# A change to a kernel

A Trainium2 kernel in raw Bass. Each change is traced through the code before it is run; then its result is given, and at the end why.

## The inputs

From the reference program:

~~~python
D_MODEL = 1024
BATCH = 1
SEQ = 512
DEPTH = 1
H_A = 8
DQK_A = D_MODEL // 16
DV_A = D_MODEL // 8
QK_A = H_A * DQK_A
V_A = H_A * DV_A
CHUNK = 64
CONV_K = 4
H_B = 8
HD_B = D_MODEL // 8
W_B = H_B * HD_B
QBLK = 128
D_FF = 4 * D_MODEL
EPS = 1e-6
IN_SIZES = (QK_A, QK_A, V_A, V_A, H_A, H_A, W_B, W_B, W_B, D_MODEL, D_MODEL)
IN_COLS = sum(IN_SIZES)
N_MIXERS = 2
RMS_EPS = 1e-6
GN_EPS = 1e-6
NEG_INF = -1e30
NSA_HEADS = 16
NSA_HEAD_DIM = 64
NSA_KV_GROUPS = 4
NSA_Q_PER_GROUP = NSA_HEADS // NSA_KV_GROUPS
NSA_WIDTH = NSA_HEADS * NSA_HEAD_DIM
NSA_KV_WIDTH = NSA_KV_GROUPS * NSA_HEAD_DIM
CMP_BLOCK = 32
CMP_STRIDE = 16
CMP_HIDDEN = 256
SLC_BLOCK = 64
SLC_TOPN = 16
SLC_Q_BLOCK = 32
WIN_SIZE = 512
WIN_Q_BLOCK = 128
FORCED_SCORE = 1e3
NSA_PROJ = NSA_WIDTH + 6 * NSA_KV_WIDTH + 3 * NSA_HEADS + 3 * NSA_WIDTH
REL_BUCKETS = 32
REL_MAX_DIST = 128
RET_HEADS = 4
RET_QK_DIM = 256
RET_V_DIM = 512
RET_QK_WIDTH = RET_HEADS * RET_QK_DIM
RET_CHUNK = 128
def setup_inputs(seed=0):
    out = dict(first_inputs(seed))
    for name, value in second_inputs(seed + 1).items():
        if name != "x":
            out[name + "_2"] = value
    return out
def setup_inputs(seed=0):
    import zlib
    import numpy as np
    out = dict(_drawn_inputs(seed))
    spreads = {}
    factors = {'b_gate': 8.0, 'sb_q_norm_g': 3.121, 'sb_k_norm_g': 2.911, 'nsa_cmp_k_pos_2': 2.681}
    for name, (base, spread) in spreads.items():
        noise = np.random.default_rng([zlib.crc32(name.encode()), seed]).standard_normal(out[name].shape)
        drawn = base * np.exp(spread * noise) if base else spread * noise
        out[name] = __import__('jax').numpy.asarray(drawn.astype(out[name].dtype))
    for name, factor in factors.items():
        out[name] = (out[name] * factor).astype(out[name].dtype)
    return out
~~~

## The kernel

This version passes the check below. Parts that the changes do not touch are left out, as marked.

~~~python
from contextlib import ExitStack
import numpy as np
import concourse.bass as bass
from concourse import mybir
ALU = mybir.AluOpType
ACT = mybir.ActivationFunctionType
AX_X = mybir.AxisListType.X
F32 = mybir.dt.float32
F32R = mybir.dt.float32r
P = 128
S = 512
D = 1024
TB = S // P
KT = D // P
SLAB = 256
WIDE = 512
HALF_K = KT // 2
HALF_S = S // 2
M1, M2, M6, M5, M7, M3, M4 = range(7)
PRODUCTS = 7
EPS = 1e-6
# ... lines 22 to 26 left out
HN = 16
DH = 64
GN = 4
NCMP = 31
CPAD = 32
# ... lines 32 to 37 left out
NQ, NKC, NVC, NKS, NVS, NKW, NVW, NG, NZ = 0, 1024, 1280, 1536, 1792, 2048, 2304, 2560, 2608
# ... lines 39 to 44 left out
V_MIX, V_MLP, V_PRE, V_MNORM, V_CONV, V_BGATE, V_POSK, V_POSV, V_QN, V_KN, V_ROWS = (
    0, 8, 16, 24, 32, 64, 80, 96, 112, 113, 114)
# ... lines 47 to 76 left out
        self.eng, self.sem, self.n, self.shift = eng, sem, 0, 0
    def link(self, ins):
        ins.then_inc(self.sem, 1)
        self.n += 1
        self.eng.wait_ge(self.sem, self.n + self.shift)
def program(nc, a, out):
    with ExitStack() as ctx:
        def sem(name):
            return ctx.enter_context(nc.semaphore(name))
        base = -(-nc.sbuf_base // 64) * 64
        top = [base]
        def sb(name, shape, dt=F32, at=None):
            size = int(np.prod(shape[1:])) * 4
            if at is None:
                at = top[0]
                top[0] += -(-size // 32) * 32
                assert top[0] <= nc.sbuf_usable_end, (name, top[0])
            return nc.alloc_sbuf_tensor_at(name, shape, dt, offset=at)
        x_sb = sb("x_sb", [P, TB, D])
        act_hi = sb("act_hi", [P, KT, S], F32R)
        act_lo = sb("act_lo", [P, KT, S], F32R)
        w_raw = [sb(f"w_raw{i}", [P, KT, SLAB]) for i in range(2)]
        w_hi = [sb(f"w_hi{i}", [P, KT, SLAB], F32R) for i in range(2)]
        w_lo = [sb(f"w_lo{i}", [P, KT, SLAB], F32R) for i in range(2)]
        arena = top[0]
        K16 = 16384
        top[0] += 6 * K16
        xn = [sb(f"xn{b}", [P, D], at=arena + 2 * K16 + 4096 * b if b < 3
                 else arena + 5 * K16) for b in range(TB)]
# ... lines 106 to 134 left out
        mix2_parts = [sb(f"mix2_{part}", [P, HALF_K, HALF_S], F32R, at=arena + 5 * K16 + 4096 * (1 + e))
                      for e, part in enumerate(("hi", "lo"))]
        prod1 = sb("prod1", [P, 2, WIDE], at=arena + 5 * K16 + 12288)
# ... lines 138 to 145 stand in the diff
        o_w = [sb(f"o_w{i}", [P, 2, 256], at=arena + 3 * K16 + 8192 * i) for i in range(2)]
        k_hi = [sb(f"k_hi{i}", [P, S], F32R, at=arena + 3 * K16 + (10240, 14336)[i]) for i in range(2)]
# ... lines 148 to 157 left out
        v_diag = sb("v_diag", [P, GN, 4, DH], at=arena + 4 * K16 + 4096)
# ... lines 159 to 170 left out
        ssq = sb("ssq", [P, 4, TB])
        rstd = sb("rstd", [P, 4, TB])
# ... lines 173 to 182 left out
        w2v = sb("w2v", [P, 2, DH], at=arena + 5 * K16 + 8704)
        hid_v = sb("hid_v", [P, 2, GN, 4, CPAD], at=arena + 5 * K16 + 10240)
# ... lines 185 to 200 left out
        ps_g = ctx.enter_context(nc.psum_tensor("ps_g", [P, 2, 512], F32))
        ps_z = ctx.enter_context(nc.psum_tensor("ps_z", [P, 1536], F32))
        ps_t = ctx.enter_context(nc.psum_tensor("ps_t", [P, 1536], F32))
        ident = cst[:, C_ID:C_ID + P]
# ... lines 205 to 213 left out
        raw_landed = [sem(f"raw_landed{i}") for i in range(2)]
        hi_done = sem("hi_done")
        lo_done = sem("lo_done")
        tile_ready = sem("tile_ready")
        half_done = sem("half_done")
# ... lines 219 to 226 left out
        sq_done = sem("sq_done")
        var_ready = sem("var_ready")
        std_ready = sem("std_ready")
        xn_ready = sem("xn_ready")
        norm_done = sem("norm_done")
        norm_hi = sem("norm_hi")
        norm_lo = sem("norm_lo")
# ... lines 234 to 244 left out
        prod_added = sem("prod_added")
# ... lines 246 to 277 left out
        b_sfx = sem("b_sfx")
        b_min = sem("b_min")
# ... lines 280 to 285 stand in the diff
        bias_out = sem("bias_out")
        w1_in = sem("w1_in")
        cmp_ready = sem("cmp_ready")
        hid_mm = sem("hid_mm")
        hid_ready = sem("hid_ready")
        hid_pad = sem("hid_pad")
        kvc_mm = sem("kvc_mm")
        kvc_ready = sem("kvc_ready")
# ... lines 294 to 319 left out
        W, NW = a["w_in"], a["nsa_w_in"]
        slabs = []
        def add(kind, mat, col0, n, row0=0, w=SLAB):
            first = len(slabs)
            for i in range(n):
                slabs.append((mat, row0, col0 + i * w, w, kind, i, None))
            return first
        def add_wide(kind, mat, col0, n, row0=0):
            first = len(slabs)
            for i in range(n):
                for half in range(2):
                    slabs.append((mat, row0 + half * HALF_K * P, col0 + i * WIDE, WIDE, kind, i, half))
            return first
        N_QA = add("conv", W, QA, 4)
        N_IF = add("if", W, IF, 1, w=P)
# ... lines 335 to 340 left out
        N_WO = add_wide("wo", a["w_out"], 0, 2)
        N_MLP = len(slabs)
        for quarter in range(4):
# ... lines 344 to 357 stand in the diff
        N_ZW = add_wide("zw", NW, NZ + 8 * SLAB, 2)
        N_NO = add_wide("no", a["nsa_w_out"], 0, 2)
        N_ALL = len(slabs)
        MLP_SLABS = 4 + PRODUCTS
        SB_CUT = 4
# ... lines 363 to 369 stand in the diff
            return slabs[n][3] // P if slabs[n][4] in FEATURE else TB
        def k_half(n):
            return slabs[n][6]
        def take(kind, bank=None):
            if bank is None:
                bank = (taken[0] + taken[1]) % 2
# ... lines 376 to 400 left out
        tile_of[N_ALL] = len(kinds)
        raw_of, raw_before, raw_turn, raw_turns, last = {}, {}, {}, [0, 0], [None, None]
        for n in range(N_ALL):
            if slabs[n][4] == "down":
                if slabs[n][5] == M7:
                    raw_of[n] = raw_of[n - M7 - 2]
                    last[raw_of[n]] = n
# ... lines 408 to 414 stand in the diff
            act_count.append(act_count[-1] + BY_ACT.get(kind, 0))
# ... lines 416 to 419 left out
        for h in range(HB):
            BC_ROWS[4 + h] = h
            for e in range(2):
                f = HB * e + h
# ... lines 424 to 430 stand in the diff
            g = bank_of[t]
            return ps_g[:, g, :] if g < 2 else ps_z[:, (g - 2) * 512:(g - 1) * 512]
        def free(t):
            return tile_free[bank_of[t]]
        def wait_tile_free(eng, t):
            eng.wait_ge(free(t), turn_of[t] + 1)
        def wait_bank(pe, t):
            if turn_of[t]:
                pe.wait_ge(free(t), turn_of[t])
        def wait_slab_used(eng, n):
            if slabs[n][4] == "down":
                eng.wait_ge(prod_done, 2 * (PRODUCTS * slabs[n][1] + slabs[n][5] + 1))
            elif k_half(n) == 0:
                eng.wait_ge(half_done, half_of[n] + 1)
# ... lines 445 to 460 left out
        def slab_view(buf, n):
            if k_half(n) is None and slabs[n][4] != "down":
                return buf[:, :, 0:slabs[n][3]]
            return buf[:].rearrange("p k n -> p (k n)").rearrange("p (k n) -> p k n", n=WIDE)
        def split_hi(act, n):
            if n >= N_ALL:
                return
            b = n % 2
            wait_raw(act, n)
            if n >= 2:
                wait_slab_used(act, n - 2)
            nc.scalar.activation(slab_view(w_hi[b], n), slab_view(raw(n), n), ACT.Copy).then_inc(hi_done, 1)
        def split_lo(dve, n):
            if n >= N_ALL:
                return
            b = n % 2
            dve.wait_ge(hi_done, n + 1)
            nc.vector.tensor_tensor(slab_view(w_lo[b], n), slab_view(raw(n), n),
                                    slab_view(w_hi[b], n).bitcast(F32), ALU.subtract).then_inc(lo_done, 1)
        def mm_tile(pe, n, i, hi=act_hi, lo=act_lo, ks=range(KT), activation_ready=None):
# ... lines 481 to 501 left out
        def mm_half(pe, n, i, first_tile=None, hi=act_hi, lo=act_lo, activation_ready=None):
# ... lines 503 to 507 left out
            wh, wl = slab_view(w_hi[b], n), slab_view(w_lo[b], n)
# ... lines 509 to 518 left out
            elif i == TB - 1:
                mm.then_inc(half_done, 1)
        def mm_slab(pe, n, first_tile=None, hi=act_hi, lo=act_lo, activation_ready=None):
            for i in range(tiles_of(n)):
                if k_half(n) is None:
                    mm_tile(pe, n, i, hi, lo, activation_ready=activation_ready)
                else:
                    mm_half(pe, n, i, first_tile, hi, lo, activation_ready=activation_ready)
        def feature_bank(n, k):
            if k < 2:
# ... lines 529 to 535 stand in the diff
                    mm = nc.tensor.transpose(feature_bank(n, k)[:, b * P:(b + 1) * P],
                                             src(b)[:, k * P:(k + 1) * P], ident)
                    if b == TB - 1:
                        mm.then_inc(tile_ready if k < 2 else norm_done, 1)
            for j in range(TB - 1):
                block_ready(j)
# ... lines 542 to 557 stand in the diff
                wait_bank(pe, t0 + k)
                for j in range(TB - 1):
                    turn(j, (k,))
            block_ready(TB - 1)
            turn(TB - 1, range(KT))
# ... lines 563 to 569 stand in the diff
        def tile_done(eng, t):
# ... lines 571 to 575 left out
        def act_feature_tile(act, n, k, which, gain):
# ... lines 577 to 583 stand in the diff
        def dve_feature_tile(dve, n, k, which, gain):
            t = norm_tile_of[n] + k
# ... lines 586 to 592 stand in the diff
            else:
                ins = nc.vector.scalar_tensor_tensor(act_lo[:, k, :], src, col(gain, k), hi, ALU.mult,
                                                     ALU.subtract)
            ins.then_inc(free(t) if k < 2 else norm_lo, 1)
        def act_evacuate(act, n, i):
            kind, s = slabs[n][4], slabs[n][5]
            t = tile_of[n] + i
            g, done = (bank_of[t] if k_half(n) is None else i) % 2, free(t)
# ... lines 601 to 609 left out
            if kind in ("va", "vb"):
                dst = v_a if kind == "va" else v_b
# ... lines 612 to 624 left out
            elif kind == "up":
# ... lines 626 to 630 left out
                nc.scalar.copy(up_parts[j][0][:, k, cols], up_raw[j][:, k, cols]).then_inc(ev_act, 1)
            elif kind == "nq":
                half = f // 2 % 2
                for e in range(2):
                    dst = qn[64 * half:64 * half + 64, 4 * (f // 4) + (2 * f + e) % 4, :]
                    ins = nc.scalar.mul(dst, ps_g[64 * e:64 * e + 64, g, :], DH ** -0.5)
                ins.then_inc(done, 1)
            elif kind in ("nkc", "nvc"):
                pair = pairk if kind == "nkc" else pairv
                for e in range(2):
                    src = ps_g[64 * e:64 * e + 64, g, :]
                    nc.scalar.copy(pair[0:64, 2 * i + e, :], src)
                    ins = nc.scalar.copy(pair[64:128, 2 * i + e, 0:S - 1], src[:, 1:S])
                ins.then_inc(done, 1)
# ... lines 645 to 653 stand in the diff
                after_act(act, t, -1)
                nc.scalar.activation(ev_t[:, g, :], bank(t), ACT.Square,
                                     accum_out=ssq_y[:, i, s:s + 1]).then_inc(ev_act, 1)
            elif kind == "zw":
# ... lines 658 to 661 left out
                nc.scalar.activation(ev_t[:, g, :], bank(t), ACT.Tanh, scale=0.5).then_inc(ev_act, 1)
# ... lines 663 to 665 left out
        def dve_evacuate(dve, order, n, i):
            kind, s = slabs[n][4], slabs[n][5]
            t = tile_of[n] + i
            g, done = (bank_of[t] if k_half(n) is None else i) % 2, free(t)
# ... lines 670 to 672 left out
            if kind == "conv":
# ... lines 674 to 678 left out
                for back in (1, 2, 3):
                    w = col(V_CONV, 8 * (3 - back) + f)
                    ins = nc.vector.scalar_tensor_tensor(y[:, back:S], ps[:, 0:S - back], w,
# ... lines 682 to 736 left out
            elif kind == "no":
                after_act(dve, t, 1)
                nc.vector.tensor_tensor(y2[:, i, cols], ps, gain_bc[:, cols], ALU.mult)\
                    .then_inc(done, 1)
# ... lines 741 to 750 left out
        def act_slab(act, n):
            split_hi(act, n + 1)
# ... lines 753 to 759 stand in the diff
            for p, (j0, j1) in enumerate(NORM_PARTS[which], parts_before(which)):
                for j in range(j0, j1):
                    block_there(j)
                    ins = nc.scalar.activation(xn[j][:], x_sb[:, j, :], ACT.Square,
                                               accum_out=ssq[:, which, j:j + 1])
                ins.then_inc(sq_done, 1)
                act.wait_ge(var_ready, p + 1)
                nc.scalar.activation(rstd[:, which, j0:j1], ssq[:, which, j0:j1],
                                     ACT.Sqrt).then_inc(std_ready, 1)
        def dve_rms(dve, order, which):
            parts, first = NORM_PARTS[which], parts_before(which)
            def mean_square(p):
                if p < len(parts):
                    dve.wait_ge(sq_done, first + p + 1)
                    v = ssq[:, which, parts[p][0]:parts[p][1]]
                    nc.vector.tensor_scalar(v, v, 1.0 / D, EPS, ALU.mult, ALU.add).then_inc(var_ready, 1)
            mean_square(0)
            for p, (j0, j1) in enumerate(parts):
                dve.wait_ge(std_ready, first + p + 1)
                r = rstd[:, which, j0:j1]
                order.link(nc.vector.reciprocal(r, r))
                for j in range(j0, j1):
                    nc.vector.tensor_scalar(xn[j][:], x_sb[:, j, :], rstd[:, which, j:j + 1], None,
# ... lines 783 to 788 stand in the diff
            return prod_count(q, p, i)
# ... lines 790 to 801 left out
        MIXED = ((mix1[:], (up_parts[0][0][:, :, HALF_S:S], up_parts[0][1][:, :, HALF_S:S])),
# ... lines 803 to 809 left out
        def _(sp):
            def load_slab(n):
                mat, row0, col0, w, _, _, kh = slabs[n]
# ... lines 813 to 818 stand in the diff
                    return
                parts = ((0, 0, 32), (32, HA, w - 32)) if n == N_IF else ((0, 0, w),)
                for at, skip, m in parts:
                    src = mat[row0:row0 + D, col0 + skip:col0 + skip + m]
                    sp.dma_start(w_raw[b][:, :, at:at + m], src.rearrange("(k p) n -> p k n", p=P))\
                        .then_inc(raw_landed[b], 16)
            x_rows = a["x"].rearrange("(b p) n -> p b n", p=P)
            for b in range(TB):
                sp.dma_start(x_sb[:, b, :], x_rows[:, b, :]).then_inc(x_in[b], 16)
            for name, (r0, k) in VEC_PARTS[:SYNC_VECS]:
                sp.dma_start(vec_rows[r0:r0 + k, :], a[name]).then_inc(vec_in, 16)
# ... lines 830 to 834 left out
            def load_down(q, i):
# ... lines 836 to 842 left out
                src = down_rows[:, q, i % 2, :, WIDE * (i // 2):WIDE * (i // 2 + 1)]
                sp.dma_start(down_raw[i][:], src).then_inc(down_in[i], 16)
            for q in range(4):
# ... lines 846 to 851 left out
                else:
# ... lines 853 to 856 left out
                    load_down(q, 3)
# ... lines 858 to 866 stand in the diff
                    for dst, name in ((w2k, "nsa_cmp_k_w2"), (w2v, "nsa_cmp_v_w2")):
                        sp.dma_start(dst[:], a[name].rearrange("(k p) n -> p k n", p=P))\
                            .then_inc(w1_in, 16)
                if n == N_NO:
                    sp.wait_ge(s_pv, 32)
                    sp.dma_start(gain_bc[:], a["post_gain"].partition_broadcast(P)).then_inc(gain_in, 16)
                load_slab(n)
            out_rows = out.rearrange("(b p) n -> p b n", p=P)
            for b in range(TB):
                sp.wait_ge(out_ready, b + 1)
                sp.dma_start(out_rows[:, b, :], xo[:, b, :]).then_inc(out_done, 16)
            sp.wait_ge(out_done, 16 * TB)
        @block.tensor
        def _(pe):
# ... lines 881 to 1011 left out
            for n in range(N_GB, N_GB + 4):
                mm_slab(pe, n)
            for n in range(N_WO, N_WO + 4):
# ... lines 1015 to 1021 stand in the diff
                hi, lo = down_operand(p)
                wh, wl = slab_view(w_hi[n % 2], n), slab_view(w_lo[n % 2], n)
                if p in (M1, M2):
                    for k in range(HALF_K):
# ... lines 1026 to 1032 stand in the diff
                        pe.wait_ge(prod_added, added(q - 1, M2, i))
                    elif p == M5 and q:
                        pe.wait_ge(prod_added, added(q - 1, M3, i))
                    elif p == M6:
                        pe.wait_ge(prod_copied, 2 * q + i + 1)
                    elif p == M7:
                        pe.wait_ge(prod_added, added(q, M6, i))
                    elif p == M3:
                        pe.wait_ge(prod_added, added(q, M5, i))
                    elif p == M4:
                        pe.wait_ge(prod_added, added(q, M7, i))
# ... lines 1044 to 1052 left out
                    mm.then_inc(prod_done, 1)
            for q in range(4):
# ... lines 1055 to 1069 stand in the diff
                    pe.wait_ge(w1_in, 64)
                    pe.wait_ge(b_out, HB)
                    pe.wait_ge(b_attn, HB)
                else:
                    pe.wait_ge(hid_ready, 1)
# ... lines 1075 to 1081 left out
            wait_tile_free(pe, tile_of[N_NG])
            for b in range(TB):
# ... lines 1084 to 1091 stand in the diff
                    mm = nc.tensor.matmul(ps_z[half:half + 64, g // 2 * NCMP:(g // 2 + 1) * NCMP],
                                          w2k[:, m, :], hid[:, m, g * NCMP:(g + 1) * NCMP],
# ... lines 1094 to 1100 stand in the diff
                    wait_tile_free(pe, end_tile(N_NQ + 3) - 1)
                    wait_tile_free(pe, end_tile(N_NQ + 3) - 2)
# ... lines 1103 to 1132 left out
            def scores(u):
                pe.wait_ge(s_q, u + 1)
                pe.wait_ge(s_k, u // 4 + 1)
                if u == 0:
                    pe.wait_ge(c_log, TB)
                    pe.wait_ge(c_out, TB - 1)
                else:
                    pe.wait_ge(s_max, u)
                for b in (3, 2, 0, 1):
                    at, w = ROWS_AT[b], ROWS_W[b]
                    if b == 1 and u >= 2:
                        pe.wait_ge(s_f, u - 1)
                    for j, keys in enumerate((k_hi, k_lo)):
# ... lines 1146 to 1174 stand in the diff
                          for blocks in ((0, 3), (1, 2))]
                for pair in zip(*halves):
# ... lines 1177 to 1230 left out
        def _(act):
# ... lines 1232 to 1337 left out
            def mixed_hi(q, s, ks):
# ... lines 1339 to 1343 left out
                src, dst = MIXED[s]
                nc.scalar.copy(dst[0][:, ks, :], src[:, ks, :]).then_inc(mix_hi[s], 1)
            def copy_product(q, i):
# ... lines 1347 to 1349 left out
                nc.scalar.copy(prod1[:, i, :], down_bank(M1, i)).then_inc(prod_copied, 1)
            for q in range(4):
                n = N_MLP + MLP_SLABS * q
                for f in range(8):
# ... lines 1354 to 1360 left out
                    act_evacuate(act, n + j, i)
                    if f > HALF_K:
# ... lines 1363 to 1369 stand in the diff
                            mixed_hi(q, s, slice(HALF_K - 1, HALF_K))
                        copy_product(q, 1)
# ... lines 1372 to 1380 stand in the diff
                    src, dst = ps_t[:, m * 512:m * 512 + GN * NCMP], hid[:, m, :]
                    if which:
                        src = src.rearrange("p (g c) -> p g c", c=NCMP).unsqueeze(2)\
                            .broadcast_to([P, GN, 4, NCMP])
# ... lines 1385 to 1401 stand in the diff
                if u >= 2:
# ... lines 1403 to 1405 left out
                nc.scalar.copy(q_parts[u % 2][half:half + 64, :],
                               qn[half:half + 64, 4 * (h // 8) + h % 4, :]).then_inc(s_q_hi, 1)
# ... lines 1408 to 1417 stand in the diff
                ins.then_inc(s_k_hi, 1)
            def exps(u):
                act.wait_ge(s_max, u + 1)
                for b in range(TB):
                    p = probs[u % 2][:, ROWS_AT[b]:ROWS_AT[b] + ROWS_W[b]]
                    ins = nc.scalar.activation(p, p, ACT.Exp, bias=rneg[:, u % 2, b:b + 1],
                                               accum_out=rsum[:, u % 2, b:b + 1])
                ins.then_inc(s_probs, 1)
            def cmp_exp(b):
# ... lines 1427 to 1438 stand in the diff
                    q_hi(1)
# ... lines 1440 to 1442 left out
                nc.scalar.copy(cpt[b % 2][:], ps_t[:, 512 * (b % 2):512 * (b % 2) + 512]
# ... lines 1444 to 1455 stand in the diff
                    act.wait_ge(s_pv, u)
                nc.scalar.copy(probs_t[:, 0:512], ps_t[:, 0:512]).then_inc(s_ta, 1)
# ... lines 1458 to 1484 left out
        def _(dve):
# ... lines 1486 to 1499 left out
            def a_lo(h):
# ... lines 1501 to 1505 left out
                for to in (own, other):
                    ins = nc.vector.tensor_tensor(a_q_lo[to, :], qk_a[own, ft, :],
# ... lines 1508 to 1569 left out
            for h in range(HB):
# ... lines 1571 to 1582 left out
                for b in range(TB):
                    zd = ps_z[:, CAUSAL_AT[b]:CAUSAL_AT[b] + P]
                    ins = nc.vector.tensor_tensor(zd, zd, cst[:, C_MIN:C_MIN + P], ALU.min)
# ... lines 1586 to 1632 left out
            def add_product(q, p, i):
                x = x_block(*{M1: (0, 0), M2: (0, 0), M6: (0, 1), M5: (1, 1), M7: (1, 1), M3: (0, 1),
                              M4: (1, 0)}[p], i)
                if p == M1:
                    dve.wait_ge(prod_copied, 2 * q + i + 1)
                    src = prod1[:, i, :]
                else:
                    dve.wait_ge(prod_done, prod_count(q, p, i))
                    src = down_bank(p, i)
                if p in (M2, M7, M3):
                    dve.wait_ge(prod_added, added(q, {M2: M1, M7: M5, M3: M6}[p], i))
                nc.vector.tensor_tensor(x, x, src, ALU.add).then_inc(prod_added, 1)
            for q in range(4):
                n = N_MLP + MLP_SLABS * q
                for f in range(8):
# ... lines 1648 to 1658 left out
                    if f >= HALF_K:
                        mix_up(q, f - HALF_K)
# ... lines 1661 to 1667 stand in the diff
                    split_lo(dve, n + 4 + p + 1)
                    if p == M2:
# ... lines 1670 to 1672 left out
                        for i in range(2):
                            add_product(q, M1, i)
                    if p == M6:
# ... lines 1676 to 1704 stand in the diff
                    dve.wait_ge(cb_ready, 16 * TB)
# ... lines 1706 to 1708 left out
                for gg in range(2):
                    at = 512 * (b % 2) + 4 * gg * 2 * CPAD
                    ins = nc.vector.tensor_tensor(
# ... lines 1712 to 1725 left out
            def row_max(u):
# ... lines 1727 to 1734 left out
                                                         ALU.max, rmax[:, u % 2, b:b + 1])
# ... lines 1736 to 1757 stand in the diff
                for e, ps in enumerate(cmp_outputs(b)):
                    ins = nc.vector.tensor_tensor(
# ... lines 1760 to 1763 left out
            for u in range(32):
# ... lines 1765 to 1779 left out
                for c, back in ((0, 1), (1, -1)):
# ... lines 1781 to 1785 left out
                    ins = nc.vector.tensor_tensor(
# ... lines 1787 to 1973 left out
~~~

## The check

Each version is built for the chip and then run in the instruction-level simulator with its race detector on. The run must end, and the outputs must be finite and agree with the reference within bounds. A version can fail by a data race, a semaphore race, a deadlock, NaN or inf, wrong values, a read of memory that it has not written, or a refusal by the build. The simulator fills memory that was never written with NaN and refuses most reads of bytes that still belong to an earlier tile.

## Change 1, to the kernel above

~~~diff
--- before.py
+++ after.py
@@ -138,8 +138,8 @@
         qn = sb("qn", [P, 8, S], at=arena)
         ks = sb("ks", [P, 2, S], at=arena + K16)
         kw = sb("kw", [P, 2, S], at=arena + K16 + 4096)
-        vs = sb("vs", [P, TB, 256], at=arena + K16 + 8192)
-        vw = sb("vw", [P, TB, 256], at=arena + K16 + 12288)
+        vsw = sb("vsw", [P, 2, TB, 256], at=arena + K16 + 8192)
+        pre_bc = sb("pre_bc", [P, D], at=arena + 5 * K16 + 12288)
         o_a = sb("o_a", [P, TB, D], at=arena + 2 * K16)
         o_b = sb("o_b", [P, TB, D], at=arena + 4 * K16)
         q_parts = [sb(f"q_parts{i}", [P, S], F32R, at=arena + 3 * K16 + 2048 * (1 + i)) for i in range(2)]
@@ -280,6 +280,11 @@
         b_attn = sem("b_attn")
         b_pv = sem("b_pv")
         b_out = sem("b_out")
+        pre_in = sem("pre_in")
+        second_t = sem("second_t")
+        second_hi = sem("second_hi")
+        second_lo = sem("second_lo")
+        table_asked = sem("table_asked")
         nsa_in = sem("nsa_in")
         oh_mm = sem("oh_mm")
         oh_cp = sem("oh_cp")
@@ -344,14 +349,13 @@
             add("up", a["w_up"], quarter * D, 4)
             for p in range(PRODUCTS):
                 slabs.append((None, quarter, 0, WIDE, "down", p, None))
-        N_NQ = add("nq", NW, NQ, 4)
+        N_V = add_wide("nv", NW, NVS, 1)
         N_KC = add("nkc", NW, NKC, 1)
         N_VC = add("nvc", NW, NVC, 1)
         N_NG = add("ng", NW, NG, 1, w=P)
+        N_NQ = add("nq", NW, NQ, 4)
         N_KS = add("nks", NW, NKS, 1)
         N_KW = add("nkw", NW, NKW, 1)
-        N_VS = add("nvs", NW, NVS, 1)
-        N_VW = add("nvw", NW, NVW, 1)
         N_NZ = len(slabs)
         for z in (0, 1, 2, 4, 5, 6, 3, 7):
             slabs.append((NW, 0, NZ + z * SLAB, SLAB, "nz", z, None))
@@ -363,7 +367,7 @@
         FEATURE = {"conv", "if", "ng", "qb", "oa", "ga", "gb", "up", "nq", "nkc", "nvc", "nks", "nkw"}
         BY_ACT = {"norm": 1, "conv": 1, "no": 1, "oa": 1, "ga": 1, "gb": 2, "up": 3, "nz": 1, "zw": 1}
         BY_DVE = {"gb": 1}
-        norm_before = {N_QA, N_MLP, N_NQ, N_NO}
+        norm_before = {N_QA, N_MLP, N_NO}
         tile_of, norm_tile_of, half_of, kinds = {}, {}, {}, []
         bank_of, turn_of, taken = [], [], [0] * 4
         def tiles_of(n):
@@ -408,7 +412,7 @@
                 continue
             b = n % 2 if n < N_MLP else 1 - raw_of[before]
             raw_of[n], raw_before[n], last[b] = b, last[b], n
-            raw_turns[b] += 2 if n == N_IF else 1
+            raw_turns[b] += 2 if slabs[n][4] in ("if", "nv") else 1
             raw_turn[n], before = raw_turns[b], n
         act_count, dve_count = [0], [0]
         for kind in kinds:
@@ -424,7 +428,7 @@
                 BC_ROWS[bc_load(h, e)] = HB * (1 + f % 2) + f // 2
         def cmp_outputs(b):
             return (ps_t[:, 0:512] if b == TB - 1 else ps_z[:, 1024:1536]), ps_t[:, 1024:1536]
-        CMP_TILES = (((N_VS, 2),), ((N_VS, 3), (N_VW, 0)), ((N_VW, 1),), ((N_VW, 2), (N_VW, 3)))
+        CMP_TILES = ((N_KS, 1, 0, KT), (N_KW, 0, 0, KT), (N_KW, 1, 0, HALF_K), (N_KW, 1, HALF_K, KT))
         def end_tile(n):
             return tile_of[n] + tiles_of(n)
         def bank(t):
@@ -529,7 +533,7 @@
                 return bank(norm_tile_of[n] + k)
             k -= 2
             return (ps_z, ps_t)[k // 3][:, k % 3 * 512:(k % 3 + 1) * 512]
-        def feature_tiles(pe, n, src, block_ready, between=None, before=None, late=None):
+        def feature_tiles(pe, n, src, block_ready, between=None, before=None):
             t0 = norm_tile_of[n]
             def turn(b, ks):
                 for k in ks:
@@ -542,16 +546,7 @@
                 if j == 0 and before is not None:
                     wait_tile_free(pe, tile_of[before])
                     wait_tile_free(pe, tile_of[before] + 1)
-                if late is None:
-                    turn(j, range(2, KT))
-                elif j == 0:
-                    turn(j, (2, 3, 5, 6))
-                else:
-                    if j == 1:
-                        turn(j, (2, 3, 5, 6))
-                        late()
-                        turn(0, (4, 7))
-                    turn(j, (4, 7) if j == 1 else range(2, KT))
+                turn(j, range(2, KT))
             if between is not None:
                 between()
             for k in (0, 1):
@@ -563,7 +558,7 @@
         def features_ready(pe, n, which):
             def wait(k):
                 if k >= 2:
-                    pe.wait_ge(norm_lo, 6 * which + k - 1)
+                    pe.wait_ge(norm_lo, 6 * FEATURE_NORM[which] + k - 1)
                 elif k == 1:
                     wait_tile_free(pe, norm_tile_of[n] + 1)
             return wait
@@ -577,7 +572,7 @@
             if k < 2:
                 tile_done(act, norm_tile_of[n] + k)
             else:
-                act.wait_ge(norm_done, 6 * which + k - 1)
+                act.wait_ge(norm_done, 6 * FEATURE_NORM[which] + k - 1)
             scale = 1.0 if gain is None else col(gain, k)
             nc.scalar.activation(act_hi[:, k, :], feature_bank(n, k), ACT.Copy,
                                  scale=scale).then_inc(ev_act if k < 2 else norm_hi, 1)
@@ -586,7 +581,7 @@
             if k < 2:
                 after_act(dve, t, 1)
             else:
-                dve.wait_ge(norm_hi, 6 * which + k - 1)
+                dve.wait_ge(norm_hi, 6 * FEATURE_NORM[which] + k - 1)
             src, hi = feature_bank(n, k), act_hi[:, k, :].bitcast(F32)
             if gain is None:
                 ins = nc.vector.tensor_tensor(act_lo[:, k, :], src, hi, ALU.subtract)
@@ -645,9 +640,8 @@
             elif kind in ("nks", "nkw"):
                 dst = ks if kind == "nks" else kw
                 nc.scalar.copy(dst[:, i, :], ps_g[:, g, :]).then_inc(done, 1)
-            elif kind in ("nvs", "nvw"):
-                dst = vs if kind == "nvs" else vw
-                nc.scalar.copy(dst[:, i, :], ps_g[:, g, 0:SLAB]).then_inc(done, 1)
+            elif kind == "nv":
+                nc.scalar.copy(vsw[:, :, i, :], bank(t).rearrange("p (e n) -> p e n", e=2)).then_inc(done, 1)
             elif kind == "ng":
                 nc.scalar.activation(gate_f[:], ps_g[0:48, g, :], ACT.Tanh, scale=0.5).then_inc(done, 1)
             elif kind == "no":
@@ -753,7 +747,7 @@
             if k_half(n) != 0:
                 for i in range(tiles_of(n)):
                     act_evacuate(act, n, i)
-        NORM_PARTS = (((0, 1), (1, 3), (3, 4)), ((0, 3), (3, 4)), ((0, 3), (3, 4)))
+        NORM_PARTS = (((0, 1), (1, 3), (3, 4)), ((0, 3), (3, 4)), ((0, 1), (1, 2), (2, 3), (3, 4)))
         def parts_before(which):
             return sum(len(parts) for parts in NORM_PARTS[:which])
         def act_rms(act, which, block_there):
@@ -783,6 +777,13 @@
                                             ALU.mult).then_inc(xn_ready, 1)
                     if j == (j0 if which else j1 - 1):
                         mean_square(p + 1)
+        FEATURE_NORM = {0: 0, 1: 1, 3: 2}
+        def second_bank(b, j):
+            if b % 2 == 0:
+                return ps_t[:, 512 * j:512 * j + 512]
+            return (ps_z, ps_t)[j][:, 1024:1536]
+        def second_blocks(t, b, j):
+            return t[:, 4 * j:4 * j + 4, b * P:(b + 1) * P]
         def prod_count(q, p, i):
             return 2 * (PRODUCTS * q + p) + i + 1
         def added(q, p, i):
@@ -813,6 +814,12 @@
                 b = raw_of[n]
                 if raw_before[n] is not None:
                     sp.wait_ge(lo_done, raw_before[n] + 1)
+                if slabs[n][4] == "nv":
+                    for e, at in enumerate((NVS, NVW)):
+                        src = mat[row0:row0 + HALF_K * P, at:at + 256].rearrange("(k p) n -> p k n", p=P)
+                        sp.dma_start(slab_view(w_raw[b], n)[:, :, 256 * e:256 * e + 256], src)\
+                            .then_inc(raw_landed[b], 16)
+                    return
                 if kh is not None:
                     src = mat[row0:row0 + HALF_K * P, col0:col0 + w].rearrange("(k p) n -> p k n", p=P)
                     sp.dma_start(slab_view(w_raw[b], n), src).then_inc(raw_landed[b], 16)
@@ -858,9 +865,11 @@
                     load_down(q, 1)
                 load_slab(n + 2)
                 load_slab(n + 3)
-            for n in range(N_NQ, N_ALL):
-                if n == N_KC:
-                    wait_tile_free(sp, tile_of[N_NQ] - 1)
+            sp.wait_ge(prod_added, added(3, M1, 1))
+            sp.dma_start(pre_bc[:], a["pre_g"].rearrange("a b -> (a b)").partition_broadcast(P)).then_inc(pre_in, 16)
+            for n in range(N_V, N_ALL):
+                if n == N_NG:
+                    sp.wait_ge(second_t, 2 * TB)
                     for dst, name in ((w1k, "nsa_cmp_k_w1"), (w1v, "nsa_cmp_v_w1")):
                         sp.dma_start(dst[:], a[name].rearrange("(k p) n -> p k n", p=P))\
                             .then_inc(w1_in, 16)
@@ -1015,7 +1024,7 @@
                 mm_slab(pe, n, tile_of[N_GB] if n == N_WO else None, y_hi, y_lo)
             feature_tiles(pe, N_MLP, lambda b: xn[b], lambda b: pe.wait_ge(xn_ready, TB + b + 1),
                           before=N_MLP - 1)
-            def down_product(q, p):
+            def down_product(q, p, tiles=range(2)):
                 n = N_MLP + MLP_SLABS * q + 4 + p
                 up0 = tile_of[n - p - 4]
                 pe.wait_ge(lo_done, n + 1)
@@ -1026,7 +1035,7 @@
                         wait_tile_free(pe, up0 + HALF_K * p + k)
                 elif p in (M7, M3):
                     pe.wait_ge(mix_lo[2 if p == M7 else 3], q + 1)
-                for i in range(2):
+                for i in tiles:
                     if p == M1 and q:
                         pe.wait_ge(prod_added, added(q - 1, M4, i))
                     elif p == M2 and q:
@@ -1055,15 +1064,44 @@
                 n = N_MLP + MLP_SLABS * q
                 for j in range(4):
                     mm_slab(pe, n + j, activation_ready=features_ready(pe, N_MLP, 1) if q == j == 0 else None)
-                for p in range(PRODUCTS):
+                for p in range(PRODUCTS if q < 3 else M4):
                     down_product(q, p)
-            def late_banks():
-                pe.wait_ge(prod_added, added(3, M4, 1))
-            pe.wait_ge(prod_added, added(3, M3, 1))
-            feature_tiles(pe, N_NQ, lambda b: xn[b], lambda j: pe.wait_ge(xn_ready, 2 * TB + j + 1),
-                          late=late_banks)
-            for n in range(N_NQ, N_KS + 1):
-                mm_slab(pe, n, activation_ready=features_ready(pe, n, 2) if n == N_NQ else None)
+            def second_turns(b):
+                pe.wait_ge(xn_ready, 2 * TB + b + 1)
+                for j in range(2):
+                    if b == 0:
+                        pe.wait_ge(prod_added, added(3, M3, 1))
+                    elif b == 1:
+                        pe.wait_ge(prod_added, added(3, M4, 1))
+                    else:
+                        pe.wait_ge(second_lo, 2 * (b - 2) + j + 1)
+                    for k in range(4):
+                        mm = nc.tensor.transpose(second_bank(b, j)[:, k * P:(k + 1) * P],
+                                                 xn[b][:, (4 * j + k) * P:(4 * j + k + 1) * P], ident)
+                    mm.then_inc(second_t, 1)
+            down_product(3, M4, (0,))
+            second_turns(0)
+            down_product(3, M4, (1,))
+            pe.wait_ge(lo_done, N_V + 1)
+            wh, wl = slab_view(w_hi[N_V % 2], N_V), slab_view(w_lo[N_V % 2], N_V)
+            for b in range(TB):
+                t, m = tile_of[N_V] + b, slice(b * P, (b + 1) * P)
+                wait_bank(pe, t)
+                pe.wait_ge(second_hi, 2 * b + 1)
+                for k in range(HALF_K):
+                    nc.tensor.matmul(bank(t), act_hi[:, k, m], wh[:, k, :], start=(k == 0), stop=False)
+                    nc.tensor.matmul(bank(t), act_hi[:, k, m], wl[:, k, :], start=False, stop=False)
+                    if k == 0:
+                        pe.wait_ge(second_lo, 2 * b + 1)
+                    mm = nc.tensor.matmul(bank(t), act_lo[:, k, m], wh[:, k, :], start=False, stop=False)
+                    if k == 2 and b < TB - 1:
+                        second_turns(b + 1)
+            mm.then_inc(half_done, 1)
+            for b in range(TB):
+                pe.wait_ge(second_lo, 2 * b + 2)
+                mm_half(pe, N_V + 1, b)
+            for n in (N_KC, N_VC, N_NG, N_NQ):
+                mm_slab(pe, n)
             def compress(which, w1):
                 pe.wait_ge(cmp_ready, which + 1)
                 if which == 0:
@@ -1084,8 +1122,9 @@
                 mm = nc.tensor.transpose(ps_t[:, 1024 + 48 * b:1024 + 48 * (b + 1)],
                                          gate_f[:, b * P:(b + 1) * P], ident[0:48, 0:48])
             mm.then_inc(gates_mm, 1)
-            mm_tile(pe, N_KW, 0)
+            mm_slab(pe, N_NQ + 1)
             pe.wait_ge(hid_ready, 1)
+            wait_tile_free(pe, tile_of[N_V])
             for g in range(GN):
                 half = 64 * (g % 2)
                 for m in range(2):
@@ -1094,7 +1133,17 @@
                                           start=(m == 0), stop=(m == 1))
             mm.then_inc(kvc_mm, 1)
             compress(1, w1v)
-            mm_tile(pe, N_KW, 1)
+            mm_slab(pe, N_NQ + 2)
+            pe.wait_ge(hid_ready, 2)
+            pe.wait_ge(hid_pad, 1)
+            for g in range(GN):
+                for m in range(2):
+                    mm = nc.tensor.matmul(ps_z[:, 1024 + g * DH:1024 + (g + 1) * DH],
+                                          hid_v[:, m, g, :, :].rearrange("p r c -> p (r c)"),
+                                          w2v[:, m, :],
+                                          start=(m == 0), stop=(m == 1))
+            mm.then_inc(kvc_mm, 1)
+            mm_slab(pe, N_NQ + 3)
             def cmp_scores(b):
                 if b == 0:
                     pe.wait_ge(kvc_ready, 1)
@@ -1146,29 +1195,20 @@
                         mm = nc.tensor.matmul(ps_z[:, at:at + w], q_parts[u % 2][:, b * P:(b + 1) * P],
                                               keys[u // 4 % 2][:, 0:w], start=(j == 0), stop=(j == 1))
                 mm.then_inc(s_scores, 1)
+            mm_tile(pe, N_KS, 0, ks=range(HALF_K))
             cmp_scores(0)
-            pe.wait_ge(hid_ready, 2)
-            pe.wait_ge(hid_pad, 1)
-            for g in range(GN):
-                for m in range(2):
-                    mm = nc.tensor.matmul(ps_z[:, 1024 + g * DH:1024 + (g + 1) * DH],
-                                          hid_v[:, m, g, :, :].rearrange("p r c -> p (r c)"),
-                                          w2v[:, m, :],
-                                          start=(m == 0), stop=(m == 1))
-            mm.then_inc(kvc_mm, 1)
-            mm_tile(pe, N_VS, 0)
-            mm_tile(pe, N_VS, 1)
+            mm_tile(pe, N_KS, 0, ks=range(HALF_K, KT))
             for b in range(TB):
                 cmp_transposes(b)
                 if b < TB - 1:
                     cmp_scores(b + 1)
-                for n, i in CMP_TILES[b]:
-                    if (n, i) == (N_VW, 3):
-                        scores(0)
-                    mm_tile(pe, n, i)
+                else:
+                    scores(0)
+                n, i, k0, k1 = CMP_TILES[b]
+                mm_tile(pe, n, i, ks=range(k0, k1))
                 cmp_values(b)
             def values_of(u):
-                g, values = u % HN // 4, (vs, vw)[u // HN]
+                g, values = u % HN // 4, vsw[:, u // HN]
                 if u < 31:
                     pe.wait_ge(s_max, u + 2)
                 halves = [[(at, b, s) for at, b in enumerate(blocks) for s in range(b + 1)]
@@ -1363,7 +1403,7 @@
                         for s in (1, 0):
                             mixed_hi(q, s, slice(f - HALF_K - 1, f - HALF_K))
                 copy_product(q, 0)
-                for p in range(M2, PRODUCTS):
+                for p in range(M2, PRODUCTS if q < 3 else M4):
                     split_hi(act, n + 4 + p + 1)
                     if p == M2:
                         for s in (1, 0):
@@ -1372,9 +1412,36 @@
                     elif p == M6:
                         mixed_hi(q, 2, slice(0, HALF_K))
                         mixed_hi(q, 3, slice(0, HALF_K))
-            act_rms(act, 2, lambda b: act.wait_ge(prod_added, added(3, (M3, M4)[b // 2], b % 2)))
-            for k in range(KT):
-                act_feature_tile(act, N_NQ, k, 2, V_PRE)
+            def second_squares(b):
+                act.wait_ge(prod_added, added(3, (M3, M4)[b // 2], b % 2))
+                nc.scalar.activation(xn[b][:], x_sb[:, b, :], ACT.Square,
+                                     accum_out=ssq[:, 2, b:b + 1]).then_inc(sq_done, 1)
+            def second_root(b):
+                act.wait_ge(var_ready, parts_before(2) + b + 1)
+                nc.scalar.activation(rstd[:, 2, b:b + 1], ssq[:, 2, b:b + 1], ACT.Sqrt).then_inc(std_ready, 1)
+            def second_high(b, j):
+                act.wait_ge(second_t, 2 * b + j + 1)
+                nc.scalar.copy(second_blocks(act_hi, b, j), second_bank(b, j).rearrange("p (k t) -> p k t", t=P))\
+                    .then_inc(second_hi, 1)
+            nc.scalar.activation(rstd[:, 2, 0:1], ssq[:, 1, 0:1], ACT.Sqrt).then_inc(table_asked, 1)
+            act.wait_ge(table_asked, 1)
+            second_squares(0)
+            second_root(0)
+            split_hi(act, N_V)
+            second_squares(1)
+            second_root(1)
+            second_high(0, 0)
+            second_high(0, 1)
+            second_squares(2)
+            split_hi(act, N_V + 1)
+            second_root(2)
+            second_high(1, 0)
+            second_high(1, 1)
+            second_squares(3)
+            second_root(3)
+            for b in (2, 3):
+                for j in range(2):
+                    second_high(b, j)
             def hidden(which):
                 act.wait_ge(hid_mm, which + 1)
                 for m in range(2):
@@ -1385,17 +1452,12 @@
                         dst = hid_v[:, m, :, :, 0:NCMP]
                     ins = nc.scalar.activation(dst, src, ACT.Silu)
                 ins.then_inc(hid_ready, 1)
-            for n in range(N_NQ, N_KS + 1):
+            for n in range(N_V + 1, N_KS):
                 split_hi(act, n + 1)
-                if n == N_KC:
-                    wait_tile_free(act, norm_tile_of[N_NQ] + 1)
+                if n in (N_NQ + 1, N_NQ + 2):
+                    hidden(n - N_NQ - 1)
                 for i in range(tiles_of(n)):
                     act_evacuate(act, n, i)
-            split_hi(act, N_KW + 1)
-            hidden(0)
-            act_evacuate(act, N_KW, 0)
-            hidden(1)
-            act_evacuate(act, N_KW, 1)
             def q_hi(u):
                 h = u % HN
                 half = 64 * (h // 4 % 2)
@@ -1408,10 +1470,11 @@
             def key_hi(c):
                 keys, g = (ks, kw)[c // GN], c % GN
                 half = 64 * (g % 2)
-                if c == 0:
-                    wait_tile_free(act, end_tile(N_KW) - 1)
-                    wait_tile_free(act, end_tile(N_KW) - 2)
-                elif c >= 2:
+                if c in (0, GN):
+                    n = (N_KS, N_KW)[c // GN]
+                    wait_tile_free(act, end_tile(n) - 1)
+                    wait_tile_free(act, end_tile(n) - 2)
+                if c >= 2:
                     act.wait_ge(s_scores, 4 * (c - 1))
                 for to in (0, 64):
                     ins = nc.scalar.copy(k_hi[c % 2][to:to + 64, :], keys[half:half + 64, g // 2, :])
@@ -1427,12 +1490,12 @@
                 act.wait_ge(c_log, b + 1)
                 log = clog[b % 2][:, :, 0:NCMP]
                 nc.scalar.activation(log, log, ACT.Exp).then_inc(c_exp, 1)
-            split_hi(act, N_VS + 1)
+            split_hi(act, N_KW)
             cmp_exp(0)
-            act_evacuate(act, N_VS, 0)
-            act_evacuate(act, N_VS, 1)
+            act_evacuate(act, N_KS, 0)
             for b in range(TB):
                 if b == 1:
+                    split_hi(act, N_NZ)
                     key_hi(0)
                     q_hi(0)
                 if b == 2:
@@ -1444,12 +1507,11 @@
                                .rearrange("p (g t) -> p g t", t=P)).then_inc(c_tc, 1)
                 if b < TB - 1:
                     cmp_exp(b + 1)
-                for n, i in CMP_TILES[b]:
-                    if (n, i) == (N_VW, 3):
-                        exps(0)
+                else:
+                    exps(0)
+                n, i, _, k1 = CMP_TILES[b]
+                if k1 == KT:
                     act_evacuate(act, n, i)
-                    if (n, i) == (N_VS, 3):
-                        split_hi(act, N_VW + 1)
             for u in range(32):
                 act.wait_ge(s_t, u + 1)
                 if u:
@@ -1661,7 +1723,7 @@
                     if f > HALF_K:
                         for s in (1, 0):
                             mixed_lo(q, s, slice(f - HALF_K - 1, f - HALF_K))
-                for p in range(M2, PRODUCTS):
+                for p in range(M2, PRODUCTS if q < 3 else M4):
                     if p > M2:
                         for i in range(2):
                             add_product(q, p - 1, i)
@@ -1676,29 +1738,75 @@
                         mixed_lo(q, 2, slice(0, HALF_K))
                     elif p == M5:
                         mixed_lo(q, 3, slice(0, HALF_K))
-                for i in range(2):
-                    add_product(q, M4, i)
-            dve_rms(dve, order, 2)
-            for k in range(KT):
-                dve_feature_tile(dve, N_NQ, k, 2, V_PRE)
-            for n in range(N_NQ, N_KS + 1):
+                if q < 3:
+                    for i in range(2):
+                        add_product(q, M4, i)
+            def second_mean(b):
+                dve.wait_ge(sq_done, parts_before(2) + b + 1)
+                v = ssq[:, 2, b:b + 1]
+                nc.vector.tensor_scalar(v, v, 1.0 / D, EPS, ALU.mult, ALU.add).then_inc(var_ready, 1)
+            def second_normed(b):
+                dve.wait_ge(std_ready, parts_before(2) + b + 1)
+                r = rstd[:, 2, b:b + 1]
+                order.link(nc.vector.reciprocal(r, r))
+                if b == 0:
+                    dve.wait_ge(pre_in, 16)
+                nc.vector.scalar_tensor_tensor(xn[b][:], x_sb[:, b, :], r, pre_bc[:], ALU.mult, ALU.mult)\
+                    .then_inc(xn_ready, 1)
+            def second_low(b, j):
+                dve.wait_ge(second_hi, 2 * b + j + 1)
+                nc.vector.tensor_tensor(second_blocks(act_lo, b, j),
+                                        second_bank(b, j).rearrange("p (k t) -> p k t", t=P),
+                                        second_blocks(act_hi, b, j).bitcast(F32), ALU.subtract).then_inc(second_lo, 1)
+            add_product(3, M3, 0)
+            second_mean(0)
+            second_normed(0)
+            add_product(3, M3, 1)
+            split_lo(dve, N_V)
+            second_mean(1)
+            second_low(0, 0)
+            add_product(3, M4, 0)
+            second_normed(1)
+            second_low(0, 1)
+            second_mean(2)
+            add_product(3, M4, 1)
+            second_low(1, 0)
+            second_normed(2)
+            second_mean(3)
+            second_low(1, 1)
+            second_low(2, 0)
+            second_normed(3)
+            split_lo(dve, N_V + 1)
+            second_low(2, 1)
+            second_low(3, 0)
+            second_low(3, 1)
+            nc.vector.memset(hid_v[:, :, :, :, NCMP:CPAD], 0.0).then_inc(hid_pad, 1)
+            for n in range(N_V + 1, N_NQ):
                 split_lo(dve, n + 1)
-            nc.vector.memset(hid_v[:, :, :, :, NCMP:CPAD], 0.0).then_inc(hid_pad, 1)
+            split_lo(dve, N_NQ + 1)
             dve.wait_ge(gates_mm, 1)
             nc.vector.tensor_scalar(gates_n[:], ps_t[:, 1024:1024 + TB * 48]
                                     .rearrange("p (b c) -> p b c", c=48), 1.0, 0.25, ALU.add,
                                     ALU.mult).then_inc(gates_ready, 1)
-            split_lo(dve, N_KW + 1)
+            split_lo(dve, N_NQ + 2)
             dve.wait_ge(kvc_mm, 1)
             for e in range(2):
                 half = slice(64 * e, 64 * e + 64)
                 ins = nc.vector.tensor_copy(k_diag[half, :, e, 0:NCMP],
                                             ps_z[half, 0:2 * NCMP].rearrange("p (t c) -> p t c", c=NCMP))
             ins.then_inc(kvc_ready, 1)
+            split_lo(dve, N_NQ + 3)
             dve.wait_ge(hid_mm, 2)
             order.link(nc.vector.memset(v_diag[:], 0.0))
             for i in range(2):
                 order.link(nc.vector.memset(clog[i][:, :, NCMP:CPAD], 0.0))
+            dve.wait_ge(kvc_mm, 2)
+            for r in range(4):
+                rows_r = slice(CPAD * r, CPAD * (r + 1))
+                ins = nc.vector.tensor_copy(v_diag[rows_r, :, r, :], ps_z[rows_r, 1024:1024 + GN * DH]
+                                            .rearrange("p (g d) -> p g d", d=DH))
+            ins.then_inc(kvc_ready, 1)
+            split_lo(dve, N_KS)
             def cmp_logits(b):
                 dve.wait_ge(c_scores, b + 1)
                 if b == 0:
@@ -1736,22 +1844,16 @@
                 order.link(ins)
                 nc.vector.tensor_scalar(rneg[:, u % 2, :], rmax[:, u % 2, :], -1.0, None, ALU.mult)\
                     .then_inc(s_max, 1)
-            split_lo(dve, N_VS + 1)
+            split_lo(dve, N_KW)
             cmp_logits(0)
             dve.wait_ge(gates_ready, 1)
-            dve.wait_ge(kvc_mm, 2)
-            for r in range(4):
-                rows_r = slice(CPAD * r, CPAD * (r + 1))
-                ins = nc.vector.tensor_copy(v_diag[rows_r, :, r, :], ps_z[rows_r, 1024:1024 + GN * DH]
-                                            .rearrange("p (g d) -> p g d", d=DH))
-            ins.then_inc(kvc_ready, 1)
             cmp_sums(0)
             for b in range(TB):
                 if b < TB - 1:
                     cmp_logits(b + 1)
                     cmp_sums(b + 1)
                 if b == 1:
-                    split_lo(dve, N_VW + 1)
+                    split_lo(dve, N_NZ)
                 if b == TB - 1:
                     row_max(0)
                 dve.wait_ge(c_pv, b + 1)
~~~

### Trace

1. The hunks in order.
- Layout: `vs`/`vw` become `vsw` (8192 B at K16+8192). `pre_bc` takes 4096 B at 5·K16+12288, the bytes of `prod1`.
- Five semaphores are added.
- Slab order becomes nv (two wide halves), nkc, nvc, ng, nq×4, nks, nkw. The norm tiles before `N_NQ` go. nv raw turns count two DMAs. `CMP_TILES` holds nks/nkw pieces.
- `late` goes. Norm counts pass through `FEATURE_NORM`. There is an nv evacuation, and `NORM_PARTS[2]` has four parts.
- SP: two nv DMAs per half, the `pre_bc` load, and w1 moved to `N_NG`.
- PE: M4 is split, per-block transposes go to `second_bank`, N_V is hand-written, and kvc 2 comes earlier.
- ACT and DVE: matching `second_*` sequences, with compression interleaved with nq slabs.

2. Slab count and raw semaphores. Old: 4+1+1+1+1+1+1+1 = 11. New: 2+1+1+1+4+1+1 = 11. Parity of the later slabs is kept. Each nv half issues two DMAs of +16, and `raw_turns[b] += 2` applies to each half. The view is 4×512 = 2048 = KT·SLAB elements, with 256-column halves at 0 and 256, from NVS=1792 and NVW=2304. The evacuation `rearrange("p (e n)")` sends e=0 to selected values and e=1 to window values, as `vsw[:, u // HN]` reads. These agree.

3. Could `pre_bc` overwrite live `prod1`? SP waits `added(3, M1, 1)`, incremented by the DVE add that reads `prod1[:, 1]`, the last read. `pre_bc` ends exactly at 6·K16. mix2 ends at 5·K16+12288 and xn[3] at 5·K16+4096. DVE waits `pre_in` 16 before the first use. `hid_v` covers 5·K16+10240..14336 and so overlaps `pre_bc`. Its pad memset follows `second_low(3,1)`, which waits on second_hi 8, itself behind second_t 8 and xn_ready 12, so all four reads of `pre_bc` are complete. mix2_lo's last reader, M6, precedes the same second_t on PE.

4. Is anything lost by stopping at `range(M2, M4)` for q=3? Values are M2=1..M3=5. At p=5 the splits reach slab n+10, the M4 slab. The missing iteration held split N_V and the M3 adds, both now explicit. Adds run (M3,0), (M3,1), (M4,0), (M4,1), the order `added` counts.

5. Transpose banks. Old late features 4 and 7 were ps_z[1024:] and ps_t[1024:], held for M4. New b=0 uses ps_t 0 and 512 after (M3,1). b=1 uses ps_z 1024 and ps_t 1024 after (M4,1). b=2 j=0 waits second_lo 1 and b=3 j=1 waits second_lo 4, which are the DVE reads of the same bank two blocks earlier. second_lo follows second_hi, so ACT has left too. The Trainium skill reports a collision for two engines in one bank and quadrant; this chain keeps PE, ACT and DVE apart.

6. First trips by hand for deadlock. ACT squares(0) after (M3,0) gives sq_done 6, since parts_before(2)=3+2=5. DVE mean(0) gives var_ready 6 and ACT root(0) std_ready 6. DVE normed(0) gives xn_ready 9. PE has issued M4 tile 0, then transposes block 0 once DVE adds (M3,1). ACT split_hi(N_V) needs M3's slab used, prod_done 54, already reached. DVE split_lo(N_V) follows, then mean(1). ACT squares(1), root(1) and high(0,0) release second_low(0,0).

7. Middle trip. DVE adds (M4,0), does normed(1) for xn_ready 10, low(0,1), and mean(2) behind ACT squares(2). Add (M4,1) needs PE M4 tile 1, issued after block 0's transposes. ACT split_hi(N_V+1) needs prod_done 56, then root(2), then high(1,0) needing second_t 3. PE reaches it in N_V b=0, k=2, with second_hi 1 and second_lo 1 present and (M4,1) added. No cycle here.

8. Last trip. ACT squares(3) follows high(1,1), and root(3) needs DVE mean(3). DVE places mean(3) before low(1,1), so that is met. low(2,0) needs second_t 5, from PE b=1 after xn_ready 11. normed(3) gives xn_ready 12. PE b=2 then needs second_hi 5 and second_lo 5. low(3,1) gives second_lo 8. All waits are met.

9. Operand readiness in N_V. The first half reads act_hi/lo k 0..3 after second_hi 2b+1 and second_lo 2b+1, the j=0 counts of block b. The second half waits second_lo 2b+2, which implies second_hi 2b+2. Overwriting act_hi follows second_t 1, behind every q=3 up matmul on PE. The last matmul increments half_done once, as `i == TB - 1` does in `mm_half`. `start=(k == 0)` opens each group, and the transposes between go to other banks. The bank map for wide tiles is left out; `bank` limits it to ps_g and ps_z 0..1023, disjoint from all `second_bank` slices.

10. The dummy Sqrt writes rstd[:,2,0:1] before root(0); `table_asked` orders the two. In `second_normed`, the reciprocal is linked before its scalar read. The operands of `scalar_tensor_tensor` are SBUF; `second_low` has one PSUM input. `pre_bc` index k·128+p matches the old `col(gain,k)`. Are norm counts shifted? Norms 0, 1 and 3 now contribute 6 each, and norm 3 waits 6·2+k-1, consistent.

11. Compression. w1 waits second_t 8, after the last xn read and M4; w1_in still reaches 64. Pair evacuation on ACT comes after high(3,1), replacing the removed wait. hidden(0) sits at n=N_NQ+1, after split_hi(N_NQ+2). PE finishes N_NQ, compress(0) and gate transposes before it needs N_NQ+1's evacuation, and DVE split_lo(N_NQ+1) precedes the gates_mm wait. hidden(1) at N_NQ+2 needs compress(1), issued before that slab. DVE split_lo(N_NQ+3) follows kvc_mm 1, and split_lo(N_KS) follows kvc_mm 2, both issued before those slabs on PE. Writes to ps_z[0:124] follow hid_ready 1 and the nv wait; ps_z[1024:] follows second_lo 8.

12. Attention part. ACT evacuates nks tile 1 in b=0, so key_hi(0) at b=1 has its tiles. split_hi(N_NZ) needs nks used, met in PE b=0. PE at b=3 issues scores(0) before finishing nkw tile 1, and ACT waits s_max 1 before evacuating it, so no circle. c=GN waits for nkw. `mm_tile` with partial `ks` has its body left out, though the parameter exists.

13. Weighing. No step found a wait without its increment or an unordered write. The riskiest new access is reuse of ps_t/ps_z banks by `second_turns`, closed by `second_lo, 2 * (b - 2) + j + 1` together with `added(3, M3, 1)` and `added(3, M4, 1)`. Remaining doubt lies in left-out bank assignment and buffer addresses. The forecast is that the version passes.

Verdict before the run: it passes the check (chance of passing: 80 in 100).

### Result

The version passed the check. It also gave the right result on a Trainium2 chip.

## Why change 1 passed

A near version deadlocked:

~~~text
DeadlockException: Deadlock detected!
simulate(): machine quiescent with 40 timeline(s) still parked — deadlock:
  core 0 I-10966: parked on SemWait { wait: SyncWait { sync_type: semaphore, id: 199, ant_name: Some("second_hi"), wait_mode: sem_ge_imm, wait_value: Some(1), wait_reg: None }, receive_overhead_ns: 7 }
  core 0 I-12294: parked on SemWait { wait: SyncWait { sync_type: semaphore, id: 114, ant_name: Some("tile_free1"), wait_mode: sem_ge_imm, wait_value: Some(50), wait_reg: None }, receive_overhead_ns: 8 }
[cut]
~~~

From that version to this one:

~~~diff
--- before.py
+++ after.py
@@ -1764,6 +1764,6 @@
             add_product(3, M3, 1)
             split_lo(dve, N_V)
+            second_mean(1)
             second_low(0, 0)
-            second_mean(1)
             add_product(3, M4, 0)
             second_normed(1)
~~~

The place most easily broken is the interleaving of DVE and ACT around block 1. On ACT, `second_squares(1)` and `second_root(1)` stand before `second_high(0, 0)`. The root waits `var_ready` at `parts_before(2) + b + 1` = 5 + 1 + 1 = 7, and only DVE's `second_mean(1)` raises it to 7. DVE issues that mean before `second_low(0, 0)`, whose first act is to wait `second_hi` 1. So mean(1) frees root(1), root(1) lets ACT reach high(0,0), and high(0,0) frees low(0,0).

The near version put `second_low(0, 0)` before `second_mean(1)`. DVE then waited for `second_hi` 1, while ACT could not pass `var_ready` 7 to raise it: a two-engine cycle. Its message shows I-10966 parked on `second_hi` with value 1. Both DVE's low(0,0) and PE's first wide matmul wait for that value, and the message does not say which one this is. The `tile_free1` wait for 50 is likely a later consequence. The rule comes from the code: each engine passes its waits in the order issued, so a wait must not stand before the increment that its own producer needs. The same test holds later: `second_mean(3)` stands before `second_low(1, 1)` and `second_low(2, 0)`, so root(3) can pass before high(2,0) is needed.

The trace in hindsight. The forecast was right. Step 6 decided it: it runs split_lo(N_V), then mean(1), then ACT's root(1) and high(0,0), though it never writes the value 7 for `var_ready`. Steps 7 and 8 do the same for mean(2) and mean(3).

One claim in step 6 is false: "prod_done 54, already reached". After the (M3,0) add only `prod_count(3, M3, 0)` = 53 is assured; 54 comes from M3 tile 1, which PE issues without needing ACT's root(0), so the wait is met anyway.

Step 11 also gives a wrong range, `ps_z[0:124]`. The kvc 1 matmuls write columns `g // 2 * NCMP` to `(g // 2 + 1) * NCMP`, and `g // 2` is at most 1, so they cover columns 0 to 61 on both partition halves, as DVE's read of `0:2 * NCMP` shows. Those columns lie inside the range that the step checked, so its conclusion stands.

Step 9 rested on the left-out bank map and step 12 on the left-out body of `mm_tile`. The pass settles both doubts for this version.

To carry over. When per-block work is interleaved by hand on two engines, write both issue orders side by side and check that each increment the other engine needs stands before the wait that depends on that engine's later work.
